# A change to a kernel

A Trainium2 kernel in raw Bass. Each change is traced through the code before it is run; then its result is given, and at the end why.

## The inputs

From the reference program:

~~~python
D_MODEL = 2048
BATCH = 1
SEQ = 256
DEPTH = 1
DN_HEADS = 8
DN_DK = 128
DN_DV = 128
CONV_W = 4
RET_HEADS = 8
RET_DK = 64
RET_DV = 128
CHUNK = 64
ROPE_BASE = 10000.0
N_KEYS = 128
N_EXPERTS = N_KEYS * N_KEYS
PK_HEADS = 8
PK_DQ = 256
PK_TOPK = 16
TOK_BLOCK = 128
PLE_DIM = 256
EPS = 1e-6
DN_QK = DN_HEADS * DN_DK
DN_V = DN_HEADS * DN_DV
CONV_CH = 2 * DN_QK + DN_V
RET_QK = RET_HEADS * RET_DK
RET_V = RET_HEADS * RET_DV
D_MIX = DN_V + RET_V
SPLIT_SIZES = (CONV_CH, DN_V, DN_HEADS, DN_HEADS, RET_QK, RET_QK, RET_V, RET_V)
IN_COLS = CONV_CH + DN_V + 2 * DN_HEADS + 2 * RET_QK + 2 * RET_V
kernel_name = "hybrid_deltanet_retention_peer_block"
_drawn_inputs = setup_inputs
def setup_inputs(seed: int = 0) -> dict:
    key = jax.random.key(seed)
    ks = jax.random.split(key, 24)
    f32 = jnp.float32
    def nrm(k, shape, scale):
        return jax.random.normal(k, shape, f32) * scale
    def gain(k, shape):
        return 1.0 + 0.02 * jax.random.normal(k, shape, f32)
    L = DEPTH
    x = nrm(ks[0], (BATCH, SEQ, D_MODEL), 1.0)
    p = nrm(ks[1], (L, BATCH, SEQ, PLE_DIM), 1.0)
    positions = (jax.random.randint(ks[2], (BATCH, 1), 0, 1024, dtype=jnp.int32)
                 + jnp.arange(SEQ, dtype=jnp.int32)[None, :])
    norm_mix = gain(ks[3], (L, D_MODEL))
    w_in = nrm(ks[4], (L, D_MODEL, IN_COLS), D_MODEL ** -0.5)
    conv_w = nrm(ks[5], (L, CONV_CH, CONV_W), CONV_W ** -0.5)
    a_log = jnp.log(jax.random.uniform(ks[6], (L, DN_HEADS), f32, 1.0, 16.0))
    dt = jnp.exp(jax.random.uniform(ks[7], (L, DN_HEADS), f32, math.log(1e-3), math.log(1e-1)))
    dt_bias = dt + jnp.log(-jnp.expm1(-dt))
    dn_norm = gain(ks[8], (L, DN_DV))
    ret_gn_w = gain(ks[9], (L, RET_V))
    ret_gn_b = nrm(ks[10], (L, RET_V), 0.02)
    w_out = nrm(ks[11], (L, D_MIX, D_MODEL), D_MIX ** -0.5)
    norm_ffn = gain(ks[12], (L, D_MODEL))
    w_pq = nrm(ks[13], (L, D_MODEL, PK_HEADS * PK_DQ), D_MODEL ** -0.5)
    sub_keys = nrm(ks[14], (L, PK_HEADS, 2, N_KEYS, PK_DQ // 2), (PK_DQ // 2) ** -0.5)
    expert_u = nrm(ks[15], (L, N_EXPERTS, D_MODEL), D_MODEL ** -0.5)
    expert_v = nrm(ks[16], (L, N_EXPERTS, D_MODEL), PK_HEADS ** -0.5)
    norm_ple = gain(ks[17], (L, D_MODEL))
    w_ple_gate = nrm(ks[18], (L, D_MODEL, D_MODEL), D_MODEL ** -0.5)
    w_ple_proj = nrm(ks[19], (L, PLE_DIM, D_MODEL), PLE_DIM ** -0.5)
    norm_final = gain(ks[20], (D_MODEL,))
    return {"x": x, "p": p, "positions": positions, "norm_mix": norm_mix, "w_in": w_in,
            "conv_w": conv_w, "a_log": a_log, "dt_bias": dt_bias, "dn_norm": dn_norm,
            "ret_gn_w": ret_gn_w, "ret_gn_b": ret_gn_b, "w_out": w_out, "norm_ffn": norm_ffn,
            "w_pq": w_pq, "sub_keys": sub_keys, "expert_u": expert_u, "expert_v": expert_v,
            "norm_ple": norm_ple, "w_ple_gate": w_ple_gate, "w_ple_proj": w_ple_proj,
            "norm_final": norm_final}
def setup_inputs(seed=0):
    import zlib
    import numpy as np
    out = dict(_drawn_inputs(seed))
    spreads = {}
    factors = {'dn_norm': 11.183,
     'ret_gn_w': 11.174,
     'ret_gn_b': 11.436,
     'norm_ffn': 7.489,
     'norm_ple': 64.0,
     'norm_final': 8.27}
    for name, (base, spread) in spreads.items():
        noise = np.random.default_rng([zlib.crc32(name.encode()), seed]).standard_normal(out[name].shape)
        drawn = base * np.exp(spread * noise) if base else spread * noise
        out[name] = __import__('jax').numpy.asarray(drawn.astype(out[name].dtype))
    for name, factor in factors.items():
        out[name] = (out[name] * factor).astype(out[name].dtype)
    return out
~~~

## The kernel

This version passes the check below. Parts that the changes do not touch are left out, as marked.

~~~python
from contextlib import ExitStack
import numpy as np
import concourse.bass as bass
from concourse import mybir
F32 = mybir.dt.float32
F32R = mybir.dt.float32r
BF16 = mybir.dt.bfloat16
I32 = mybir.dt.int32
U32 = mybir.dt.uint32
ALU = mybir.AluOpType
ACT = mybir.ActivationFunctionType
AX_X = mybir.AxisListType.X
ds = bass.ds
P = 128
SEQ = 256
TB = SEQ // P
D = 2048
# ... lines 18 to 21 left out
CONV_CH = 3 * DN_HEADS * DK
CONV_W = 4
N_KEYS = 128
PK_HEADS = 8
TOPK = 16
# ... lines 27 to 33 left out
WEIGHINGS = TB * PK_HEADS // WEIGH_UNITS
# ... lines 35 to 37 left out
LAST_WEIGH = WEIGH_TILES * (WEIGHINGS - 1) + GATE_TILES
SPREAD = 512
G_CHUNKS = 4
G_BLOCKS = N_KEYS // G_CHUNKS
# ... lines 42 to 57 left out
FEW = 32
MANY = SEQ - FEW
FEW_GROUPS = P // FEW
FEW_STEPS = PK_HEADS * TOPK // FEW_GROUPS
FEW_FROM = P - FEW
# ... lines 63 to 67 left out
PQ_CHUNKS = PK_HEADS * 2
T_U = T_PQ + 2 * PQ_CHUNKS
CHUNKS = N_KEYS
T_V = T_U + 2 * CHUNKS
T_PLE = T_V + 2 * CHUNKS
# ... lines 73 to 86 left out
def shape_consts():
# ... lines 88 to 94 left out
    keep[:, C_TOKEN:C_TOKEN + TB] = i[:, None] + P * np.arange(TB)[None, :]
    mix = np.zeros((P, C_MIX), np.float32)
    for level in range(LEVELS):
        a, b = i[:, None] >> level, i[None, :] >> level
        mix[:, C_LEVEL + level * P:C_LEVEL + (level + 1) * P] = (a == b + 1) & (b % 2 == 0)
    mix[:, C_NEGA:C_NEGA + P] = np.where(i[:, None] > i[None, :], 0.0, MASKED)
    mix[:, C_NEGD:C_NEGD + P] = np.where(i[None, :] >= i[:, None], 0.0, MASKED)
    log_gamma = np.log1p(-np.exp2(-5.0 - np.arange(RET_HEADS)))
    rel = (i[None, :] - i[:, None]).astype(np.float64)
    for h in range(RET_HEADS):
        near = np.where(rel >= 0, np.exp(np.maximum(rel, 0) * log_gamma[h]), 0.0)
        far = np.exp((rel + P) * log_gamma[h])
        d = np.concatenate([near, far, near], axis=1) * RET_DK ** -0.5
        mix[:, C_RETD + h * 3 * P:C_RETD + (h + 1) * 3 * P] = d
# ... lines 109 to 115 stand in the diff
        def sem(name):
            return ctx.enter_context(nc.semaphore(name))
        arena = sb("arena", [P, CHUNKS * SEQ])
        raw = sb("raw", [P, RAW, TILE])
        hi = sb("hi", [P, SPLIT, TILE], F32R)
        lo = sb("lo", [P, SPLIT, TILE], F32R)
        act_pair = sb("act_pair", [P, DC, 2 * SEQ], F32R)
# ... lines 123 to 130 stand in the diff
        gate_in_sb = sb("gate_in_sb", [P, 2, G_CHUNKS * SEQ])
        ab_col = sb("ab_col", [8, 4])
        stat = sb("stat", [P, 16])
        warm = sb("warm", [P, 1])
        one = sb("one", [P, 2])
        few_stat = sb("few_stat", [P, 1])
        ps = ctx.enter_context(nc.psum_tensor("ps", [P, 8, 512], F32))
        ident = keep[:, C_IDENT:C_IDENT + P]
        iota = keep[:, C_IOTA:C_IOTA + P]
        small = gate_in_sb[:].rearrange("p a b -> p (a b)")
        gb, tmp8, gate_t = small[:, 0:SEQ], small[:, SEQ:2 * SEQ], small[:, 2 * SEQ:3 * SEQ]
        dn_w, ones_m = small[:, 768:896], small[:, 896:1024]
        diag = small[:, 1024:1024 + TB * P].rearrange("p (b n) -> p b n", b=TB)
        place = small[:, 1280:1536].bitcast(U32).rearrange("p (u r) -> p u r", u=16)
        gates_out = small[:, 1536:1792].rearrange("p (u r) -> p u r", u=16)
        zeros = stage[:, 1, :].bitcast(F32)
        ids = small[:, 0:2 * P].bitcast(U32).rearrange("p (q u r) -> p q u r", q=2, u=PK_HEADS)
        stages = [stage[:, 0, 0:2 * MANY], stage[:, 1, 0:2 * MANY], act_pair[:, 0, 0:2 * MANY], act_pair[:, 1, 0:2 * MANY]]
# ... lines 149 to 158 left out
        qkv = region(8192, 24, SEQ)
        rqk = region(14336, 8, SEQ)
        rows = region(16384, ROW_GROUPS, TB, 512)
        conv_in = region(0, 2, SEQ)
        conv_y = region(22528, 2, SEQ)
# ... lines 164 to 167 left out
        pos_i = region(24160, SEQ).bitcast(I32)
# ... lines 169 to 177 left out
        def few_slot(n, q):
            if n < FEW_STEPS:
                return q, n + 1
            m = 2 * (n - FEW_STEPS) + q
            return m % FEW_SLOTS, m // FEW_SLOTS + 1 + (FEW_STEPS if m % FEW_SLOTS < 2 else 0)
# ... lines 183 to 185 left out
        def load_tile(sp, n, slot, src, first=False):
            if not first:
                sp.wait_ge(lo_ready, n - RAW + 1)
            sp.dma_start(raw[:, slot, :], src).then_inc(weights_landed[slot], 16)
# ... lines 190 to 205 left out
        def pair_tile(pe, n, use, k, out_ap, turn=None, tokens=SEQ):
            def first_tokens(x):
                return x if tokens == SEQ else x.rearrange("p (h t) -> p h t", h=2)[:, :, 0:tokens]
# ... lines 209 to 223 left out
        def row_tile(pe, n, use, k, outs, last=7, turn=None, first_d=0):
            pe.wait_ge(hi_ready, n + 1)
            for tb in range(TB):
                for k2 in range(2):
                    if turn is not None and tb == 0:
                        wait_turned(pe, turn, 2 * k + k2, 4)
                    w, d, t = hi[:, use, k2 * 512:(k2 + 1) * 512], 2 * k + k2, slice(tb * P, tb * P + P)
# ... lines 231 to 247 left out
        def square(act, h, tb, part, parts):
            n = D // parts
            c = slice(part * n, (part + 1) * n)
            act.activation(squares_out[:, tb, c], h[:, tb, c], ACT.Square,
                           accum_out=stat[:, tb * parts + part:tb * parts + part + 1]).then_inc(squares_summed, 1)
        def warm_root(act):
            act.activation(warm[:], one[:, 1:2], ACT.Sqrt)
        def act_root(act, n):
            act.wait_ge(mean_ready, n + 1)
            act.activation(stat[:, 12:14], stat[:, 10:12], ACT.Sqrt).then_inc(root_ready, 1)
        def dve_scale(dve, n, parts, summed):
            dve.wait_ge(squares_summed, summed)
            sums = stat[:, 0:2]
            if parts > 1:
                sums = stat[:, 8:10]
                dve.tensor_reduce(sums, stat[:, 0:2 * parts].rearrange("p (b c) -> p b c", b=2), AX_X, ALU.add)
                dve.drain()
            dve.tensor_scalar(stat[:, 10:12], sums, 1.0 / D, EPS, ALU.mult, ALU.add).then_inc(mean_ready, 1)
            dve.wait_ge(root_ready, n + 1)
            dve.reciprocal(stat[:, 14:16], stat[:, 12:14])
# ... lines 268 to 270 left out
        def dve_norm(dve, n, parts, summed):
            dve_scale(dve, n, parts, summed)
            for tb in range(TB):
                e = dve.tensor_scalar(diag[:, tb], ident, stat[:, 14 + tb:15 + tb], None, ALU.mult)
# ... lines 275 to 277 left out
        def turned_rows(d, half):
            bank = d // 2 if half is None else 4 + d // 2 if half == 0 else d // 2 - 4
            return ps[:, bank, (d % 2) * SEQ:(d % 2 + 1) * SEQ]
# ... lines 281 to 337 left out
        sin_t, cos_t = region(3072, SEQ), region(3328, SEQ)
        angle, turns = region(3584, SEQ), region(3840, SEQ)
        rot = region(4096, 4, 2, SEQ)
        rot_tmp = region(6144, 4, 2, SEQ)
# ... lines 342 to 367 left out
        query_t = region(12288, PQ_CHUNKS, SEQ)
# ... lines 369 to 372 left out
        cand, cand_work = region(27136, TOPK, TOPK), region(27392, TOPK * TOPK)
        picked = region(27648, 2, TOPK, TOPK)
        key_top, key_index = region(28160, 2, TOPK), region(28192, 2, TOPK).bitcast(U32)
        key_index_f = region(28224, 2, TOPK)
        best, best_index = region(28256, TOPK), region(28272, TOPK).bitcast(U32)
        best_index_f, ranks_f = region(28288, TOPK), region(28320, 2, TOPK)
        best_all = region(22528, 16, TOPK)
        picks_all = region(22784, 2, 16, TOPK)
        gates3, place_f = region(23296, 16, TOPK), region(23600, WEIGH_UNITS, TOPK)
        gate_sum = region(23552, 16)
        experts = region(0, CHUNKS, MANY)
        few_part = keep[:, C_IOTA:C_IOTA + 2 * FEW_STEPS]
        x_few, few_rows = region(CHUNKS * MANY, D), region(CHUNKS * SEQ - D, D)
        few_sum = x_few
        few_slots = [few_rows[:, 0:TILE], few_rows[:, TILE:D], region(4608, TILE), region(4608 + TILE, TILE)]
        v_cols = [small[:, 0:8 * MANY].rearrange("p (b t) -> p b t", b=8), region(CHUNKS * MANY - 2048, 8, MANY)]
        selector_few = region(16384, P)
        ids_f = region(23600 + 64, 2, PK_HEADS, TOPK)
        ple = region(12288, TB, D)
        p_rows = region(4096, 2, SEQ)
        gate_sig = region(17408, 2, TB, 512)
        final_w = region(20480, D)
        final = region(24576, TB, D)
        keys_landed, scores_done, scores_ready = sem("keys_landed"), sem("scores_done"), sem("scores_ready")
        expert_bank, gates_in, gates_exp, gates_ready = (sem("expert_bank"), sem("gates_in"), sem("gates_exp"),
                                                         sem("gates_ready"))
        pre_ready, zeros_ready, map_cleared, gates_placed = sem("pre_ready"), sem("zeros_ready"), sem("map_cleared"), [sem(f"gates_placed{b}") for b in range(TB)]
        map_landed, gated = [sem(f"map_landed{b}") for b in range(2)], sem("gated")
        stage_hi_ready, stage_lo_ready = sem("stage_hi_ready"), sem("stage_lo_ready")
        h_back, p_landed, final_landed = sem("h_back"), sem("p_landed"), sem("final_landed")
        sigmoid_ready, out_ready, out_stored = (sem("sigmoid_ready"), [sem(f"out_ready{b}") for b in range(TB)],
                                                sem("out_stored"))
        p_hi_ready, p_lo_ready, weighted, scale_ready = (sem("p_hi_ready"), sem("p_lo_ready"), sem("weighted"),
                                                         sem("scale_ready"))
        gate_scale_ready = sem("gate_scale_ready")
# ... lines 408 to 413 stand in the diff
        ps2 = ps[:].rearrange("p (b c) n -> p b (c n)", c=2)
        spread = ps[:, 4:8, :].rearrange("p b (c t) -> p (b c) t", c=2)
        qkv2 = region(8192, 8, 512)
        neg_a = mixc[:, C_NEGA:C_NEGA + P].unsqueeze(1)
        neg_d = mixc[:, C_NEGD:C_NEGD + P].unsqueeze(1)
        level_mask = mixc[:, 0:LEVELS * P].rearrange("p (l n) -> p l n", l=LEVELS)
        ret_decay = mixc[:, C_RETD:].rearrange("p (h n) -> p h n", h=RET_HEADS)
        one_c, eps_c = one[:, 0:1], one[:, 1:2]
        trig_k, trig_p = region(6144, SEQ), region(6400, SEQ)
        def channel(what, g, j):
            b = g // 2
            return qkv[:, 8 * what + 4 * (g % 2) + j, b * P:(b + 1) * P]
        def half_of(x, level, odd):
# ... lines 427 to 435 left out
        def rotate(eng, at, x):
            x1, x2 = rqk[:, 2 * at:2 * at + 2], rqk[:, 2 * at + 2:2 * at + 4]
            sin_b, cos_b = (t.unsqueeze(1).broadcast_to([P, 2, SEQ]) for t in (sin_t, cos_t))
            t1, t2 = rot_tmp[:, at], rot_tmp[:, at + 1]
# ... lines 440 to 443 left out
            return eng.tensor_tensor(rot[:, at + x], t1, t2, ALU.add if x else ALU.subtract)
# ... lines 445 to 456 left out
        def _(sp):
            for tb in range(TB):
                sp.dma_start(xh[:, tb], x[tb * P:(tb + 1) * P, :]).then_inc(x_landed[tb], 16)
            sp.dma_start(keep[:], keep_c).then_inc(keep_landed, 16)
            sp.dma_start(ncol[:], norm_cols).then_inc(keep_landed, 16)
            for k in range(RAW):
                load_tile(sp, k, k, w_in_cols[k], first=True)
            sp.dma_start(conv_w, conv_cols).then_inc(conv_landed, 16)
            def stream(base, source, start, stop):
                with sp.Fori(start, stop) as i:
                    for k in range(RAW):
                        n, slot, _, _ = tile_at(base, i, RAW, k)
                        load_tile(sp, n, slot, source[ds(i * RAW + k, 1)].rearrange("a p f -> (a p) f"))
            stream(0, w_in_cols, 1, T_ROW // RAW)
            stream(T_ROW, w_in_rows, 0, (T_OUT - T_ROW) // RAW)
            sp.wait_ge(zeros_ready, 1)
            sp.dma_start(gate_map.rearrange("(p a f) o -> p a (f o)", p=P, f=SPREAD),
                         zeros.unsqueeze(1).broadcast_to([P, CHUNKS * MANY // SPREAD, SPREAD])).then_inc(map_cleared, 16)
            stream(T_OUT, w_out, 0, (T_PQ - T_OUT) // RAW)
            stream(T_PQ, w_pq, 0, (T_U - T_PQ) // RAW)
            stream(T_U, expert_u, 0, (T_V - T_U) // RAW)
            map_blocks = gate_map.rearrange("(p j f) o -> j p (f o)", p=P, f=G_CHUNKS * MANY)
            def load_map(j, buf):
                sp.dma_start(gate_in_sb[:, buf, 0:G_CHUNKS * MANY], map_blocks[ds(j, 1)].rearrange("a p f -> (a p) f")
                             ).then_inc(map_landed[buf], 16)
            v_tiles = v_table.rearrange("(p c) (h f) -> h c p f", c=CHUNKS, h=2)
            def value_block(j, half=0, moved=0):
                for k in range(RAW):
                    n, slot, _, _ = tile_at(T_V + CHUNKS * half, j, RAW, k)
# ... lines 486 to 492 stand in the diff
                for buf in range(2):
                    value_block(2 * m + buf)
                    sp.wait_ge(gated, 2 * m + buf + 1)
                    load_map(2 * m + buf + 2, buf)
            for buf in range(2):
                value_block(G_BLOCKS - 2 + buf)
            for start, stop, moved in SECOND_ORDER:
                with sp.Fori(start, stop) as m:
                    value_block(m, half=1, moved=moved)
            stream(T_PLE, w_ple, 0, 1)
            stream(T_GATE, w_gate, 0, (T_END - T_GATE) // RAW)
            for tb in (1, 0):
                sp.wait_ge(out_ready[tb], 2)
                sp.dma_start(out[tb * P:(tb + 1) * P, :], final[:, tb]).then_inc(out_stored, 16)
            sp.wait_ge(out_stored, 16 * TB)
        @block.scalar
        def _(act):
# ... lines 510 to 532 left out
            with act.Fori(1, CONV_CHUNKS // 4) as i:
# ... lines 534 to 537 left out
            act.dma_start(dn_w, dn_norm.partition_broadcast(P)).then_inc(consts_landed, 16)
            act.dma_start(mixed[:, 0, 0:1024], ret_gn_w.partition_broadcast(P)).then_inc(consts_landed, 16)
            act.dma_start(mixed[:, 1, 0:1024], ret_gn_b.partition_broadcast(P)).then_inc(consts_landed, 16)
            act.dma_start(pos_i, positions.partition_broadcast(P)).then_inc(consts_landed, 16)
            with act.Fori(CONV_CHUNKS // 4, CONV_CHUNKS // 2) as i:
# ... lines 543 to 546 left out
            with act.Fori(CONV_CHUNKS // 2 + 1, AB_ROUND + 1) as i:
# ... lines 548 to 550 left out
            with act.Fori(AB_ROUND + 1, IN_CHUNKS // 2) as i:
# ... lines 552 to 569 left out
            with act.Fori(0, 8) as p:
# ... lines 571 to 612 left out
            with act.Fori(2, LEVELS) as level:
# ... lines 614 to 627 left out
            for b in range(TB):
                act.wait_ge(o_mean, b + 1)
                heads = slice(8 * b, 8 * b + 8)
# ... lines 631 to 641 left out
                    for k, step in after.items():
                        if n % 8 == k and n > 8:
                            step(n // 8 - 1)
            def square_group(g, before):
                act.wait_ge(taken, before + g + 1)
                for tb in range(TB):
                    square(act, xh, tb, g, 4)
            group_rounds(T_OUT, {3: lambda g: square_group(g, TAKEN_OUT - 4)})
            for k in range(2):
                round_tile(act, *tile_at(T_PQ, 0, 4, k))
            warm_root(act)
            square_group(3, TAKEN_OUT - 4)
            act.wait_ge(h_ready, 1)
            act.dma_start(h_spill.rearrange("(b p) d -> p b d", p=P), xh).then_inc(h_spilled, 16)
# ... lines 656 to 662 stand in the diff
                for tb in range(TB):
                    act.wait_ge(scores_done, TB * q + tb + 1)
                    act.activation(scores_quad[:, q, :, tb], ps[:, score_bank(q, tb), :].rearrange("p (j n) -> p j n", j=2),
                                   ACT.Copy).then_inc(scores_ready, 1)
            for i in range(1, PQ_CHUNKS // 2):
                for k in range(4):
                    round_tile(act, *tile_at(T_PQ, i, 4, k))
                    if k == 1 and i >= 3 and i % 2 == 1:
                        copy_scores(i // 2 - 1)
            act.wait_ge(h_spilled, 16)
            act.sem_inc(expert_bank, 2)
            def gelu_chunk(c, parity):
                hold(act, "act", pre_ready, c + 1)
                act.activation(experts[:, ds(c, 1), :], pre[:, parity:parity + 1, :], ACT.Gelu).then_inc(expert_bank, 1)
            def expert_round(i, first=False):
                for c in range(2):
                    for k in range(2):
                        round_tile(act, *tile_at(T_U, i, 4, 2 * c + k))
                    if not first:
                        gelu_chunk(2 * i + c - 2, c)
                    elif c == 0:
                        copy_scores(3)
            expert_round(0, first=True)
            for w in range(WEIGHINGS):
                units = slice(WEIGH_UNITS * w, WEIGH_UNITS * (w + 1))
                act.wait_ge(gates_in, w + 1)
                act.activation(gates3[:, units], gates3[:, units], ACT.Exp).then_inc(gates_exp, 1)
                if w > 0:
                    expert_round(WEIGH_ROUNDS * w)
                if w < WEIGHINGS - 1:
                    with act.Fori(WEIGH_ROUNDS * w + 1, WEIGH_ROUNDS * (w + 1)) as i:
                        expert_round(i)
            FEW_ROUND = LAST_WEIGH // 4 + 2
# ... lines 696 to 718 stand in the diff
                    hold(act, "act", lo_used, T_V + v - 3)
                act.activation(stages[c][:, 0:MANY].unsqueeze(1), experts[:, ds(4 * r + c, 1), :],
                               ACT.Copy).then_inc(stage_hi_ready, 1)
            def value_round(half, i, here, following, first=False):
                for c in range(4):
                    v = CHUNKS * half + 4 * i + c
                    round_tile(act, T_V + v, c % RAW, c % SPLIT, T_V // RAW + CHUNKS // RAW * half + i)
                    if first and c < 2:
                        gelu_chunk(CHUNKS - 2 + c, c)
                    if c < 4 - AHEAD:
                        stage_chunk(v + AHEAD, here, c + AHEAD)
                    elif following is not None:
                        if half == 0 and c == 4 - AHEAD and i is not G_BLOCKS - 1:
# ... lines 732 to 737 left out
            with act.Fori(1, G_BLOCKS - 1) as i:
                value_round(0, i, i, i + 1)
            value_round(0, G_BLOCKS - 1, G_BLOCKS - 1, SECOND_ORDER[0][2])
            with act.Fori(0, 3) as i:
# ... lines 742 to 744 left out
            act.activation(few_act[:], few_act[:], ACT.Gelu).then_inc(few_gelu, 1)
            with act.Fori(4, 7) as i:
                value_round(1, i, i - 4, i - 3)
            value_round(1, 7, 3, 8)
            with act.Fori(8, CHUNKS // 8) as i:
                value_round(1, i, i, i + 1)
            act.wait_ge(stage_lo_ready, CHUNKS + CHUNKS // 2)
            act.dma_start(xh, h_spill.rearrange("(b p) d -> p b d", p=P)).then_inc(h_back, 16)
            act.dma_start(p_rows, p_t).then_inc(p_landed, 16)
            with act.Fori(CHUNKS // 8, G_BLOCKS - 1) as i:
# ... lines 755 to 759 left out
            act.wait_ge(stage_lo_ready, 2 * CHUNKS)
            act.dma_start(final_w, norm_final.partition_broadcast(P)).then_inc(final_landed, 16)
# ... lines 762 to 777 left out
            def sigmoid_group(g, parity):
                act.wait_ge(lo_used, T_GATE + 8 * g + 8)
                act.wait_ge(taken, TAKEN_PLE + g - 1)
                for tb in range(TB):
                    e = act.activation(gate_sig[:, parity, tb], gate_banks(parity)[:, tb], ACT.Sigmoid,
                                       scale=stat[:, 14 + tb:15 + tb])
# ... lines 784 to 791 left out
            act.activation(final[:, 0, 0:1536], final[:, 0, 0:1536], ACT.Copy, scale=stat[:, 14:15]).then_inc(out_ready[0], 1)
        @block.vector
        def _(dve):
# ... lines 795 to 803 left out
            def convolve(c, parity):
# ... lines 805 to 811 left out
                for s in range(1, CONV_W):
                    dve.drain()
                    e = dve.scalar_tensor_tensor(y[:, s:], src[:, 0:SEQ - s], conv_w[:, ds(4 * c + 3 - s, 1)],
# ... lines 815 to 827 left out
            with dve.Fori(2, CONV_CHUNKS // 2) as i:
# ... lines 829 to 835 left out
            with dve.Fori(CONV_CHUNKS // 2 + 1, AB_ROUND + 1) as i:
                chunk_round(0, i, lambda i, c: take_rqk(2 * i + c - 1, 1 - c))
            ab_rest(1)
            with dve.Fori(AB_ROUND + 1, IN_CHUNKS // 2) as i:
# ... lines 840 to 854 left out
            def gates_first():
                dve.tensor_copy(selector, ident[0:8, 0:8].unsqueeze(2).broadcast_to([8, 8, P])).then_inc(selector_ready, 1)
                dve.tensor_copy(tmp8[0:64, :], ps[0:64, 4, 0:SEQ]).then_inc(ab_copied, 1)
# ... lines 858 to 885 left out
            def invert_roots(p):
                dve.wait_ge(qk_root, p + 1)
                dve.reciprocal(roots[:, 0:SEQ], roots[:, 0:SEQ])
            def normalise(p):
                dve.reciprocal(roots[:, SEQ:], roots[:, SEQ:])
# ... lines 891 to 1024 left out
            def o_mean_square(b):
                heads = slice(8 * b, 8 * b + 8)
# ... lines 1027 to 1034 left out
            def o_scale(b):
                heads = slice(8 * b, 8 * b + 8)
# ... lines 1037 to 1069 left out
            with dve.Fori(1, 2) as i:
# ... lines 1071 to 1082 left out
            with dve.Fori(1, PQ_CHUNKS // 4) as i:
                chunk_round(T_PQ, i, lambda i, c: take_query(2 * i + c - 1, 1 - c))
            def take_pre(c, parity):
                dve.wait_ge(lo_used, T_U + 2 * c + 2)
                dve.wait_ge(expert_bank, c + 1)
                dve.tensor_reduce(pre[:, parity, :], both_halves(U_BANK + parity)[:, 0:MANY, :], AX_X,
# ... lines 1089 to 1094 left out
            def choose(unit, tile):
# ... lines 1096 to 1119 left out
                    dve.tensor_tensor(cand, key_top[:, 0].unsqueeze(2).broadcast_to([P, TOPK, TOPK]),
                                      key_top[:, 1].unsqueeze(1).broadcast_to([P, TOPK, TOPK]), ALU.add)
# ... lines 1122 to 1130 left out
                    dve.tensor_scalar(ranks_f[:, 0], best_index_f, 1.0 / TOPK, -(TOPK - 1) / (2 * TOPK), ALU.mult, ALU.add)
# ... lines 1132 to 1136 left out
                    dve.scalar_tensor_tensor(ranks_f[:, 1], ranks_f[:, 0], -float(TOPK), best_index_f, ALU.mult, ALU.add)
                    dve.drain()
                    tile(8)
                    dve.tensor_tensor(picked, iota[:, 0:TOPK].unsqueeze(1).unsqueeze(1).broadcast_to([P, 2, TOPK, TOPK]),
                                      ranks_f.unsqueeze(3).broadcast_to([P, 2, TOPK, TOPK]), ALU.is_equal)
                    dve.drain()
                    tile(9)
                    dve.tensor_tensor(picked, picked, key_index_f.unsqueeze(2).broadcast_to([P, 2, TOPK, TOPK]), ALU.mult)
                    dve.drain()
                    tile(10)
                    for k in range(2):
                        dve.tensor_reduce(picks_all[:, k, ds(unit, 1), :], picked[:, k], AX_X, ALU.add)
                    dve.drain()
                    tile(11)
            def plain(start, stop):
                with dve.Fori(start // 2, stop // 2) as i:
# ... lines 1153 to 1156 left out
            def weigh(w):
                units = slice(WEIGH_UNITS * w, WEIGH_UNITS * (w + 1))
                first = (LAST_WEIGH - WEIGH_TILES * (WEIGHINGS - 1 - w) - GATE_TILES) // 2
                top_first = best_all[:, units, 0:1].broadcast_to([P, WEIGH_UNITS, TOPK])
                dve.tensor_tensor(gates3[:, units], best_all[:, units], top_first, ALU.subtract).then_inc(gates_in, 1)
                for tb in range(TB):
                    dve.tensor_scalar(place_f[:, tb::TB], picks_all[:, 1, units][:, tb::TB], float(MANY),
                                      keep[:, C_TOKEN + tb:C_TOKEN + tb + 1], ALU.mult, ALU.add)
                dve.drain()
                dve.scalar_tensor_tensor(place_f, picks_all[:, 0, units], float(N_KEYS * MANY), place_f, ALU.mult, ALU.add)
# ... lines 1167 to 1179 left out
                dve.tensor_tensor(gates_out[:, units], gates3[:, units],
                                  gate_sum[:, 0:WEIGH_UNITS].unsqueeze(2).broadcast_to([P, WEIGH_UNITS, TOPK]), ALU.mult)
                dve.drain().then_inc(gates_ready, 1)
            def query_tile(u, k):
                n = PQ_CHUNKS + UNIT_TILES * 2 // 3 * u + 2 * (k // 3) + k % 3
                if k % 3 < 2:
                    rest_tile(dve, *tile_at(T_PQ, 0, 4, n)[:3])
                    if n % 2 == 1:
                        take_query(n // 2 - 1, (n // 2 - 1) % 2)
            dve.wait_ge(scores_ready, TB)
            for u in range(WEIGH_UNITS):
                choose(u, lambda k: query_tile(u, k))
            rest_tile(dve, *tile_at(T_U, 0, 4, 0)[:3])
            take_query(PQ_CHUNKS - 1, 1)
            weigh(0)
            dve.wait_ge(scores_ready, 8)
            for w in range(1, WEIGHINGS):
# ... lines 1197 to 1204 stand in the diff
                dve.drain()
            dve.tensor_copy(ids, ids_f).then_inc(ids_ready, 1)
# ... lines 1207 to 1213 stand in the diff
                                         ALU.mult).then_inc(x_few_ready, 1)
                plain(FEW_CHUNK + 2 * q, FEW_CHUNK + 2 * q + 2)
            plain(FEW_CHUNK + 4, CHUNKS)
            def apply_gates(j):
                dve.wait_ge(map_landed[j % 2], 16 * (j // 2) + 16)
                a = experts[:, ds(G_CHUNKS * j, G_CHUNKS), :]
                dve.tensor_tensor(a, a, gate_in_sb[:, j % 2, 0:G_CHUNKS * MANY].rearrange("p (c t) -> p c t", c=G_CHUNKS),
                                  ALU.mult).then_inc(gated, 1)
            def few_half(n, q):
                r, c = n % FEW_STEPS, slice(TILE * q, TILE * (q + 1))
                slot, landed = few_slot(n, q)
                rows_in = few_slots[slot]
                dve.wait_ge(few_landed[slot], 16 * landed)
                if n < FEW_STEPS:
                    e = dve.tensor_tensor_reduce(rows_in, rows_in, x_few[:, c], 1.0, 0.0, ALU.mult, ALU.add,
                                                 few_part[:, 2 * r + q:2 * r + q + 1])
                elif r == 0:
                    e = dve.tensor_scalar(few_sum[:, c], rows_in, few_act[:, 0:1], None, ALU.mult)
                else:
                    e = dve.scalar_tensor_tensor(few_sum[:, c], rows_in, few_act[:, r:r + 1], few_sum[:, c],
                                                 ALU.mult, ALU.add)
                e.then_inc(few_done, 1)
            def few_sums():
                dve.drain()
                dve.tensor_reduce(few_act[:], few_part.rearrange("p (r q) -> p r q", q=2), AX_X,
# ... lines 1239 to 1245 stand in the diff
            def few_work(half, i, c):
                at = 16 * half * 8 + 4 * i + c
                if at in FEW_AT:
                    FEW_AT[at]()
            FEW_AT = {}
            FEW_U_FROM, FEW_U_TO, FEW_V_FROM, FEW_V_TO = 2, 140, 147, 253
            for k, (n, q) in enumerate(halves_u):
                FEW_AT[FEW_U_FROM + k * (FEW_U_TO - FEW_U_FROM) // len(halves_u)] = lambda n=n, q=q: few_half(n, q)
            FEW_AT[FEW_U_TO] = few_sums
            FEW_AT[FEW_V_FROM - 1] = few_weigh
            for k, (n, q) in enumerate(halves_v):
                FEW_AT[FEW_V_FROM + k * (FEW_V_TO - FEW_V_FROM) // len(halves_v)] = lambda n=n, q=q: few_half(n, q)
            def stage_rest(v):
                p, c = v % CHUNKS // 4, v % 4
                r = p if v < CHUNKS else p + next(moved for start, stop, moved in SECOND_ORDER if start <= p < stop)
                dve.wait_ge(stage_hi_ready, v + 1)
                dve.tensor_tensor(stages[c][:, MANY:2 * MANY].unsqueeze(1), experts[:, ds(4 * r + c, 1), :],
                                  stages[c][:, 0:MANY].unsqueeze(1).bitcast(F32), ALU.subtract).then_inc(stage_lo_ready, 1)
            def value_tile(half, i, c):
                v = CHUNKS * half + 4 * i + c
                rest_tile(dve, T_V + v, c % RAW, c % SPLIT)
                if v + AHEAD < 2 * CHUNKS:
                    stage_rest(v + AHEAD)
            def take_half(half):
                dve.wait_ge(lo_used, T_V + CHUNKS * (half + 1))
                for b in range(8):
                    dve.tensor_reduce(v_cols[half][:, b], ps[:, b, 0:2 * MANY].rearrange("p (h t) -> p t h", h=2), AX_X,
# ... lines 1273 to 1276 left out
            for j in range(G_BLOCKS):
                for c in range(4):
                    if c == 1 and j + 1 < G_BLOCKS:
                        if j == G_BLOCKS - 2:
                            dve.wait_ge(expert_bank, CHUNKS + 2)
                        apply_gates(j + 1)
                    value_tile(0, j, c)
                    if j == 0 and c == 0:
                        take_pre(CHUNKS - 1, 1)
                    few_work(0, j, c)
            for i in range(CHUNKS // 4):
# ... lines 1288 to 1298 left out
            dve.memset(selector_few[:, 0:FEW_FROM], 0.0)
            dve.tensor_reduce(selector_few[:, FEW_FROM:P], ident.rearrange("p (g s) -> p s g", g=FEW_GROUPS), AX_X,
# ... lines 1301 to 1338 left out
            for tb in (1, 0):
                dve.scalar_tensor_tensor(final[:, tb, 1536:], xh[:, tb, 1536:], stat[:, 14 + tb:15 + tb], final_w[:, 1536:],
                                         ALU.mult, ALU.mult).then_inc(out_ready[tb], 1)
                if tb == 1:
                    dve.wait_ge(weighted, 3)
                    dve.tensor_scalar(final[:, 1, 0:1536], final[:, 1, 0:1536], stat[:, 15:16], None,
                                      ALU.mult).then_inc(out_ready[1], 1)
        @block.gpsimd
        def _(pool):
# ... lines 1348 to 1377 left out
            for x in range(2):
                rotate(pool, 2, x).then_inc(k_rotated, 1)
            pool.wait_ge(rows_silu, 2)
            z = rows[:, 0:2].rearrange("p g b c -> p (g b c)").rearrange("p (n d) -> p n d", d=P)
            pool.tensor_tensor(z, z, dn_w.unsqueeze(1).broadcast_to([P, 16, P]), ALU.mult).then_inc(z_weighted, 1)
            meet(pool)
            pool.wait_ge(map_cleared, 16)
            for w in range(WEIGHINGS):
                pool.wait_ge(gates_ready, w + 1)
                for unit in range(WEIGH_UNITS * w, WEIGH_UNITS * (w + 1)):
                    if unit >= TB:
                        pool.wait_ge(gates_placed[unit % TB], 16 * TOPK * (unit // TB))
                    for r in range(TOPK):
                        n = P if unit % TB == 0 else FEW_FROM
# ... lines 1392 to 1398 stand in the diff
                for q in range(2):
                    slot, _ = few_slot(n, q)
                    m = 2 * (n - FEW_STEPS) + q
                    if m >= FEW_SLOTS:
                        pool.wait_ge(few_done, 2 * n + q - FEW_SLOTS + 1)
                    elif m >= 2:
                        pool.wait_ge(stage_lo_ready, CHUNKS + 14)
                    elif n >= 1:
                        pool.wait_ge(few_done, 2 * n + q - 1)
                    pool.indirect_dma_start(few_slots[slot], None, table.rearrange("e (h f) -> (e h) f", h=2),
                                            bass.IndirectOffsetOnAxis(ap=few_index[:, q, r:r + 1], axis=0)
                                            ).then_inc(few_landed[slot], 16)
            pool.wait_ge(final_landed, 16)
            for g in range(3):
                pool.wait_ge(taken, TAKEN_PLE + g + 1)
                c = slice(512 * g, 512 * (g + 1))
# ... lines 1415 to 1417 left out
        def _(pe):
# ... lines 1419 to 1422 left out
            def pair_chunk(base, i, c, turn=None, bank=0, between=None, tokens=SEQ):
# ... lines 1424 to 1430 left out
            def ab_products(half):
                pe.wait_ge(ab_hi_ready, half + 1)
                pe.wait_ge(ab_lo_ready, half + 1)
                for d8 in range(8):
                    d, o = 8 * half + d8, ps[0:64, 4, 0:SEQ]
# ... lines 1436 to 1439 left out
            for start, stop in ((1, AB_ROUND), (AB_ROUND, IN_CHUNKS // 2)):
                with pe.Fori(start, stop) as i:
# ... lines 1442 to 1447 left out
            def row_groups(base, count, taken_before, turn=None, between=None, bank=0):
# ... lines 1449 to 1458 left out
                with pe.Fori(1, count // 2) as i:
# ... lines 1460 to 1480 left out
            for h in range(RET_HEADS):
# ... lines 1482 to 1485 left out
                g, rowsl = h // 4, slice(HALF * (h % 4), HALF * (h % 4 + 1))
                for m, (c0, c1), at in ((0, (0, SEQ), 0), (1, (P, SEQ), SEQ)):
                    for x12 in range(2):
                        mm = pe.matmul(ps[:, h, at:at + c1 - c0], rot[rowsl, 2 + x12, g, m * P:(m + 1) * P],
# ... lines 1490 to 1607 left out
            def expert_round(i):
                for c in range(2):
                    if not (isinstance(i, int) and i == 0):
                        pe.wait_ge(pre_ready, 2 * i + c - 1)
                    pair_chunk(T_U, i, c, bank=U_BANK, tokens=MANY,
                               between=(lambda: score_keys(3)) if isinstance(i, int) and c == 0 else None)
            expert_round(0)
            with pe.Fori(1, CHUNKS // 2) as i:
                expert_round(i)
            def value_round(half, i, first=False):
                for c in range(4):
                    v, use = CHUNKS * half + 4 * i + c, c % SPLIT
                    pe.wait_ge(hi_ready, T_V + v + 1)
                    pe.wait_ge(stage_lo_ready, v + 1)
                    for b in range(8):
                        if first and c == 0 and half == 1:
                            pe.wait_ge(v_taken, b + 1)
                        if first and c == 0 and half == 0 and b >= U_BANK:
                            pe.wait_ge(pre_ready, CHUNKS - 1 + b - U_BANK)
                        mm = pe.matmul(ps[:, b, 0:2 * MANY], hi[:, use, b * P:(b + 1) * P], stages[c],
# ... lines 1628 to 1630 left out
                    for b in range(8):
                        mm = pe.matmul(ps[:, b, 0:MANY], lo[:, use, b * P:(b + 1) * P], stages[c][:, 0:MANY],
                                       start=False, stop=False, skip_group_check=True)
                    mm.then_inc(lo_used, 1)
            def expert_rows(half):
                pe.wait_ge(v_taken, 8 + (4 if half == 0 else 8))
                for tb in range(TB):
                    if tb == 1:
                        pe.wait_ge(selector_few_ready, 1)
                        pe.wait_ge(few_done, 4 * FEW_STEPS)
                        for q in range(2):
                            c = slice(TILE * half + 512 * q, TILE * half + 512 * (q + 1))
                            pe.matmul(ps[:, 4 * half + 2 + q, :], selector_few, few_sum[:, c], start=True, stop=False,
                                      skip_group_check=True)
                    n = P if tb == 0 else FEW_FROM
# ... lines 1646 to 1654 left out
            for half in range(2):
                value_round(half, 0, first=True)
                with pe.Fori(1, CHUNKS // 4) as i:
# ... lines 1658 to 1670 left out
_OUTS = [((1, SEQ, D), "float32")]
def kernel(**inputs):
# ... lines 1673 to 1686 left out
    at = _np.cumsum([0, CONV_CH, 1024, 8, 8, 512, 512, 1024, 1024])
    conv, z, ga, gb, rq, rk, rv, rg = (w_in[:, at[i]:at[i + 1]] for i in range(8))
# ... lines 1689 to 1693 left out
    u = a["expert_u"][0].reshape(N_KEYS, N_KEYS, 2, 8, P)
    arrays = {
# ... lines 1696 to 1701 left out
        "expert_u": u.transpose(1, 2, 4, 3, 0).reshape(2 * CHUNKS, P, TILE),
# ... lines 1703 to 1706 left out
        "p_t": a["p"][0, 0].reshape(SEQ, 2, P).transpose(2, 1, 0),
        "positions": a["positions"][0],
        "norm_ffn": a["norm_ffn"][0],
        "keep_c": keep_c,
        "mix_c": mix_c,
        "norm_cols": _np.stack([by_column(a[k][0]) for k in ("norm_mix", "norm_ffn", "norm_ple")], axis=1),
        "conv_cols": a["conv_w"][0].reshape(CONV_CHUNKS, P, CONV_W).transpose(1, 0, 2).reshape(P, -1),
        "sub_keys_t": a["sub_keys"][0].reshape(2 * PK_HEADS, N_KEYS, P).transpose(2, 0, 1),
        "ab_cols": _np.stack([a["a_log"][0], a["dt_bias"][0]], axis=1),
        "dn_norm": a["dn_norm"][0],
        "ret_gn_w": a["ret_gn_w"][0],
        "ret_gn_b": a["ret_gn_b"][0],
        "norm_final": a["norm_final"],
    }
    arrays = {"in_" + k: _np.ascontiguousarray(v) for k, v in arrays.items()}
    nc = _bacc.Bacc("TRN2", target_bir_lowering=False, num_devices=1)
    args = [nc.dram_tensor(k, v.shape, _mybir.dt.from_np(v.dtype), kind="ExternalInput").ap()
            for k, v in arrays.items()]
# ... lines 1725 to 1732 stand in the diff
    return r.results[0]["out_0"].reshape(1, SEQ, D)
~~~

## The check

Each version is built for the chip and then run in the instruction-level simulator with its race detector on. The run must end, and the outputs must be finite and agree with the reference within bounds. A version can fail by a data race, a semaphore race, a deadlock, NaN or inf, wrong values, a read of memory that it has not written, or a refusal by the build. The simulator fills memory that was never written with NaN and refuses most reads of bytes that still belong to an earlier tile.

## Change 1, to the kernel above

~~~diff
--- before.py
+++ after.py
@@ -109,7 +109,7 @@
     return keep, mix
 def build(nc, x, w_in_cols, w_in_rows, w_ab, w_out, w_pq, expert_u, u_table, v_table, w_gate, w_ple, p_t,
           positions, norm_ffn, keep_c, mix_c, norm_cols, conv_cols, sub_keys_t, ab_cols, dn_norm, ret_gn_w,
-          ret_gn_b, norm_final, out, h_spill, gate_map, few_ids, few_gates, few_scales):
+          ret_gn_b, norm_final, out, h_spill, gate_map, few_picks, few_scales):
     with ExitStack() as ctx:
         def sb(name, shape, dt=F32):
             return ctx.enter_context(nc.sbuf_tensor(name, shape, dt))
@@ -123,8 +123,8 @@
         act_hi, act_lo = act_pair[:, :, 0:SEQ], act_pair[:, :, SEQ:2 * SEQ]
         pre = sb("pre", [P, 2, MANY])
         stage = sb("stage", [P, 2, 2 * SEQ], F32R)
-        few_index = sb("few_index", [P, 2, FEW_STEPS], U32)
-        few_gate = sb("few_gate", [P, FEW_STEPS])
+        few_pick = sb("few_pick", [P, 3, FEW_STEPS], U32)
+        few_index, few_gate = few_pick[:, 0:2], few_pick[:, 2].bitcast(F32)
         few_act = sb("few_act", [P, FEW_STEPS])
         keep = sb("keep", [P, C_KEEP])
         ncol = sb("ncol", [P, 3, DC])
@@ -408,6 +408,7 @@
         few_scaled, ids_ready, few_written, few_read = (sem("few_scaled"), sem("ids_ready"), sem("few_written"),
                                                         sem("few_read"))
         few_rows_in, x_few_ready, few_landed = sem("few_rows_in"), sem("x_few_ready"), [sem(f"few_landed{b}") for b in range(FEW_SLOTS)]
+        scales_written = sem("scales_written")
         few_done, few_pre, few_gelu = sem("few_done"), sem("few_pre"), sem("few_gelu")
         v_taken, rows_done, selector_few_ready = sem("v_taken"), sem("rows_done"), sem("selector_few_ready")
         psg = ps[:].rearrange("p b (j n) -> p b j n", j=4)
@@ -486,7 +487,7 @@
                     load_tile(sp, n, slot, v_tiles[half][ds((j + moved) * RAW + k, 1)].rearrange("a p f -> (a p) f"))
             for tb in range(TB):
                 sp.wait_ge(gates_placed[tb], 16 * PK_HEADS * TOPK)
-            sp.wait_ge(few_written, 16 * 3)
+            sp.wait_ge(few_written, 16 * 2)
             for buf in range(2):
                 load_map(buf, buf)
             with sp.Fori(0, G_BLOCKS // 2 - 1) as m:
@@ -656,7 +657,7 @@
             act_root(act, 1)
             act_turn(act, 2, 1)
             act.wait_ge(few_scaled, 1)
-            act.dma_start(few_scales, stat[FEW_FROM:P, 15:16]).then_inc(few_written, 16)
+            act.dma_start(few_scales, stat[FEW_FROM:P, 15:16]).then_inc(scales_written, 16)
             for k in range(2, 4):
                 round_tile(act, *tile_at(T_PQ, 0, 4, k))
             def copy_scores(q):
@@ -696,23 +697,27 @@
             with act.Fori(LAST_WEIGH // 4, FEW_ROUND) as i:
                 expert_round(i)
             act.wait_ge(ids_ready, 1)
-            act.dma_start(few_ids, ids[FEW_FROM:P]).then_inc(few_written, 16)
-            act.dma_start(few_gates, gates_out.rearrange("p (h b) r -> p h b r", b=TB)[FEW_FROM:P, :, TB - 1, :]
+            act.dma_start(few_picks[:, 0:2], ids[FEW_FROM:P]).then_inc(few_written, 16)
+            act.dma_start(few_picks[:, 2].bitcast(F32),
+                          gates_out.rearrange("p (h b) r -> p h b r", b=TB)[FEW_FROM:P, :, TB - 1, :]
                           ).then_inc(few_written, 16)
-            with act.Fori(FEW_ROUND, FEW_ROUND + 6) as i:
-                expert_round(i)
-            act.wait_ge(few_written, 16 * 3)
-            def by_group(x):
-                return x.rearrange("(g s) n -> g s n", g=FEW_GROUPS)
+            act.wait_ge(scales_written, 16)
+            for g in range(FEW_GROUPS):
+                at = slice(g * FEW, (g + 1) * FEW)
+                expert_round(FEW_ROUND + g)
+                act.dma_start(x_few[at], h_spill[MANY:SEQ, :]).then_inc(few_rows_in, 16)
+                act.dma_start(few_stat[at], few_scales).then_inc(few_read, 16)
+            expert_round(FEW_ROUND + 4)
+            act.dma_start(few_rows, norm_ffn.partition_broadcast(P)).then_inc(few_rows_in, 16)
+            expert_round(FEW_ROUND + 5)
+            act.wait_ge(few_written, 16 * 2)
             for g in range(FEW_GROUPS):
                 at = slice(g * FEW, (g + 1) * FEW)
                 picks = slice(g * FEW_STEPS, (g + 1) * FEW_STEPS)
-                act.dma_start(few_index[at], few_ids.rearrange("s q h r -> s q (h r)")[:, :, picks]).then_inc(few_read, 16)
-                act.dma_start(few_gate[at], few_gates.rearrange("s h r -> s (h r)")[:, picks]).then_inc(few_read, 16)
-                act.dma_start(few_stat[at], few_scales).then_inc(few_read, 16)
-                act.dma_start(x_few[at], h_spill[MANY:SEQ, :]).then_inc(few_rows_in, 16)
-            act.dma_start(few_rows, norm_ffn.partition_broadcast(P)).then_inc(few_rows_in, 16)
-            with act.Fori(FEW_ROUND + 6, CHUNKS // 2) as i:
+                act.dma_start(few_pick[at], few_picks.rearrange("s q h r -> s q (h r)")[:, :, picks]).then_inc(few_read, 16)
+                if g % 2 == 1:
+                    expert_round(FEW_ROUND + 6 + g // 2)
+            with act.Fori(FEW_ROUND + 8, CHUNKS // 2) as i:
                 expert_round(i)
             def stage_chunk(v, r, c, first=False):
                 if not first:
@@ -1197,8 +1202,8 @@
                 with dve.Fori(0, WEIGH_UNITS) as u:
                     choose(WEIGH_UNITS * w + u, lambda k: expert_tile(w, u, k))
                 weigh(w)
-            few_picks = picks_all.rearrange("p k (h b) r -> p k h b r", b=TB)[:, :, :, TB - 1, :]
-            dve.scalar_tensor_tensor(ids_f[:, 0], few_picks[:, 0], float(N_KEYS), few_picks[:, 1], ALU.mult, ALU.add)
+            few_chosen = picks_all.rearrange("p k (h b) r -> p k h b r", b=TB)[:, :, :, TB - 1, :]
+            dve.scalar_tensor_tensor(ids_f[:, 0], few_chosen[:, 0], float(N_KEYS), few_chosen[:, 1], ALU.mult, ALU.add)
             dve.drain()
             for q in range(2):
                 dve.tensor_scalar(ids_f[:, 1 - q], ids_f[:, 0], 2.0, 1.0 - q, ALU.mult, ALU.add)
@@ -1207,7 +1212,7 @@
             FEW_CHUNK = CHUNKS - 8
             plain(LAST_WEIGH // 2, FEW_CHUNK)
             dve.wait_ge(few_rows_in, 16 * (FEW_GROUPS + 1))
-            dve.wait_ge(few_read, 16 * 3 * FEW_GROUPS)
+            dve.wait_ge(few_read, 16 * 2 * FEW_GROUPS)
             for q in range(2):
                 c = slice(TILE * q, TILE * (q + 1))
                 dve.scalar_tensor_tensor(x_few[:, c], x_few[:, c], few_stat[:], few_rows[:, c], ALU.mult,
@@ -1239,7 +1244,7 @@
                                   ALU.add).then_inc(few_pre, 1)
             def few_weigh():
                 dve.wait_ge(few_gelu, 1)
-                dve.tensor_tensor(few_act[:], few_act[:], few_gate[:], ALU.mult)
+                dve.tensor_tensor(few_act[:], few_act[:], few_gate, ALU.mult)
                 dve.drain()
             halves_u = [(n, q) for n in range(FEW_STEPS) for q in range(2)]
             halves_v = [(n, q) for n in range(FEW_STEPS, 2 * FEW_STEPS) for q in range(2)]
@@ -1392,7 +1397,7 @@
                         pool.indirect_dma_start(
                             gate_map, bass.IndirectOffsetOnAxis(ap=place[0:n, unit, r:r + 1], axis=0),
                             gates_out[0:n, unit, r:r + 1], None, compute_op=ALU.add).then_inc(gates_placed[unit % TB], 16)
-            pool.wait_ge(few_read, 16 * 3 * FEW_GROUPS)
+            pool.wait_ge(few_read, 16 * 2 * FEW_GROUPS)
             pool.wait_ge(x_few_ready, 2)
             for n in range(2 * FEW_STEPS):
                 r, table = n % FEW_STEPS, u_table if n < FEW_STEPS else v_table
@@ -1725,8 +1730,7 @@
     args.append(nc.dram_tensor("out_0", (SEQ, D), F32, kind="ExternalOutput").ap())
     args.append(nc.dram_tensor("h_spill", (SEQ, D), F32, kind="Internal").ap())
     args.append(nc.dram_tensor("gate_map", (P * CHUNKS * MANY, 1), F32, kind="Internal").ap())
-    args.append(nc.dram_tensor("few_ids", (FEW, 2, PK_HEADS, TOPK), U32, kind="Internal").ap())
-    args.append(nc.dram_tensor("few_gates", (FEW, PK_HEADS, TOPK), F32, kind="Internal").ap())
+    args.append(nc.dram_tensor("few_picks", (FEW, 3, PK_HEADS, TOPK), U32, kind="Internal").ap())
     args.append(nc.dram_tensor("few_scales", (FEW, 1), F32, kind="Internal").ap())
     build(nc, *args)
     r = _run(nc, [arrays], core_ids=[0])
~~~

### Trace

1. The hunks, in order.
- `build` takes `few_picks` in place of `few_ids` and `few_gates`.
- SBUF `few_pick [P,3,FEW_STEPS]` U32 replaces two tensors, with views `few_index` and `few_gate`.
- New semaphore `scales_written`.
- SP's wait on `few_written` falls from 48 to 32.
- The `few_scales` store now increments `scales_written`.
- The ACT block is reordered: two stores into `few_picks`, earlier loads of `x_few`, `few_stat` and `few_rows`, unrolled rounds, then four `few_pick` loads.
- The DVE local `few_picks` becomes `few_chosen`.
- DVE and Pool wait for `few_read` at `16 * 2 * FEW_GROUPS`.
- `few_weigh` uses `few_gate` without `[:]`.
- One DRAM tensor (32,3,8,16) replaces two.

2. Arguments and names. The old signature ended `gate_map, few_ids, few_gates, few_scales`; the new one ends `gate_map, few_picks, few_scales`, and the appended tensors are `gate_map`, `few_picks`, `few_scales` in that order. The DVE function no longer assigns `few_picks`, and ACT's function does not assign it in printed lines, so ACT's `few_picks` is the parameter. Positions match.

3. Shapes. FEW = 32, FEW_GROUPS = 4, FEW_STEPS = 8*16/4 = 32.
- `few_picks[:, 0:2]` is [32,2,8,16], and `ids[FEW_FROM:P]` is [32,2,8,16], both U32.
- `few_picks[:, 2].bitcast(F32)` is [32,8,16], and the `gates_out` view with `TB - 1` fixed is [32,8,16] F32. There is no cast, which matters because the Trainium skill ties casting DMAs to the GpSimd queue while these are issued from ACT. The bitcast keeps 4-byte elements.
- Load: `few_pick[at]` is [32,3,32]; the source rearranged to "s q (h r)" and cut by `picks` is [32,3,32]. For g=0 picks are 0..31, for g=3 they are 96..127. Partitions come from dim 0 alone.
- `few_index[:, q, r:r+1]` is [128,1] U32, planes 0 and 1. `few_gate` is [128,32] F32, plane 2, the same shape as `few_act`.
SBUF bytes per partition: 64*4 + 32*4 = 384 before, 96*4 = 384 after.

4. Does each `few_pick` load read bytes already in DRAM? Both stores increment `few_written` by 16, and nothing else printed does now. ACT executes `act.wait_ge(few_written, 16 * 2)` before the first load. Two full DMAs give exactly 32, so both planes have landed. The ids store follows `wait_ge(ids_ready, 1)`, and `ids_ready` rides on the DVE copy into `ids`; the `gates_out` writes precede it on DVE, with `dve.drain().then_inc(gates_ready, 1)` inside `weigh`. The sources are finished.

5. Do the earlier `few_stat` loads precede the scales? `act.wait_ge(scales_written, 16)` stands before the loop, and the one store increments that semaphore to 16. `few_scales` is complete before any of the four reads.

6. Is SP's lower threshold safe? The SP wait protects `gate_in_sb`: `ids` lies at small columns 0..255 and `gates_out` at 1536..1791, both overwritten by `load_map`. The readers are exactly the two stores still counted in `few_written`. The scales store reads `stat`, outside `gate_in_sb`.
Could DVE rewrite `stat` column 15 while that store is reading? DVE waits for `few_read` 128, whose few_stat loads are issued after ACT's wait on `scales_written`. Later norms on DVE are therefore ordered behind the store.

7. Counts. `few_read`: four `few_stat` loads and four `few_pick` loads, 8*16 = 128; both waits ask 16*2*4 = 128. `few_rows_in`: four `x_few` loads and `few_rows`, 5*16 = 80; the wait asks 16*5 = 80. Several DMAs share each semaphore, and the skill warns that partial counts may mix, but every wait is on the full total, so only completion of all meets it.

8. The riskiest shift is early writes into the arena. `x_few` is columns 128*224 = 28672..30719, and `few_rows` is 30720..32767. Before, they were issued six rounds later. Who may still use those columns?
- `gelu_chunk` writes `experts`, which ends at 28672.
- The printed choose buffers end with `ranks_f` at 28320+32 = 28352.
- Lines 369 to 372, which may place the score buffers, are left out. Scores are written by ACT's `copy_scores`, the last in `expert_round(0)`, and are consumed by DVE `choose`, whose last call precedes `ids_ready`.
- ACT waits for `ids_ready` before the new loads, and that wait also stood before the old ones. DVE does only `plain` between there and its wait, and `take_pre` reads PSUM and writes `pre`.
- PE in those rounds reads `hi`, `lo` and activations.
No printed access to these columns falls in the six rounds gained.
The source `h_spill` is also settled: `act.wait_ge(h_spilled, 16)` came long before.

9. Round coverage. Old: FEW_ROUND..+5 in a loop, then +6..63. New: g = 0..3 gives +0..+3, then +4, +5, then g=1 gives +6, g=3 gives +7, then `Fori(FEW_ROUND + 8, 64)`. Every round occurs once. Integer indices were already used by `expert_round(WEIGH_ROUNDS * w)`, so `tile_at`, `hold` and `ds` take them.
Each round feeds tiles and gelus in the same order; inserted DMAs carry no wait.

10. Can ACT and DVE wait on each other? The last `few_pick` load pair is now issued after round FEW_ROUND+6, one round later than before. DVE waits for it after `plain(..., FEW_CHUNK)`, with FEW_CHUNK = 120. Round i gelus chunks 2i-2 and 2i-1, so FEW_ROUND+6 needs pre for chunk 2*FEW_ROUND+11.
FEW_ROUND is LAST_WEIGH//4 + 2, whose constants are left out. `query_tile` and the twelve `tile` calls suggest two units per weighing, eight weighings, and tiles per weighing somewhat above 24. At 28 and a gate count of 4, LAST_WEIGH = 200, FEW_ROUND = 52, and round 58 needs chunk 115; the following loop starts at 60. DVE's `plain` reaches tile 239, so tiles up to 4*58+3 = 235 are split before its wait, and chunk 115 is taken. A value of 32 per weighing would give FEW_ROUND = 59, and the old bound FEW_ROUND+6 = 65 would exceed 64, so it is excluded by the passing loop. The margin is a few chunks, and the cycle does not form at these sizes; the exact constant is not printed.

11. Readers after the loads. Pool waits for `few_read` 128 and `x_few_ready` 2 before `few_index` is read. `few_weigh` runs on DVE after DVE's own 128 wait, so `few_gate` is written. The slots that alias `few_rows` are gathered into only after `x_few_ready` 2, which follows the DVE reads of `few_rows`.

12. Weighing. No fault was reached. The riskiest new access is the early load of `x_few` and `few_rows` over arena columns 28672 up, closed by `act.wait_ge(ids_ready, 1)`. The remaining doubt is the unseen region lines and round constants. The forecast is that the version will pass.

Verdict before the run: it passes the check (chance of passing: 88 in 100).

### Result

The version passed the check. It also gave the right result on a Trainium2 chip.

## Why change 1 passed

A near version failed with a data race:

~~~text
RaceCondition: Single-core race (core 0)
READ(few_scales) without proper synchronization with prior op WRITE(few_scales) that updates few_written to 16, but this READ only waited on few_written >= 0. Both are SDMA packets (numbered per (queue, engine) ring, over the whole run, in the order their producers registered them): prior is packets on HWDGE queue of Activation (qActDynamicHW) engines 0,1,2,3,4,5,6,7,8,9,10,11,12,13,14,15 (#10 on engine 0); current is packets on HWDGE queue of Activation (qActDynamicHW) engines 0,1,2,3,4,5,6,7,8,9,10,11,12,13,14,15 (#14 on engine 0): same ring (engine 0), but no packet from #10 up to (not incl [cut]
[cut]
~~~

From that version to this one:

~~~diff
--- before.py
+++ after.py
@@ -409,4 +409,5 @@
                                                         sem("few_read"))
         few_rows_in, x_few_ready, few_landed = sem("few_rows_in"), sem("x_few_ready"), [sem(f"few_landed{b}") for b in range(FEW_SLOTS)]
+        scales_written = sem("scales_written")
         few_done, few_pre, few_gelu = sem("few_done"), sem("few_pre"), sem("few_gelu")
         v_taken, rows_done, selector_few_ready = sem("v_taken"), sem("rows_done"), sem("selector_few_ready")
@@ -487,5 +488,5 @@
             for tb in range(TB):
                 sp.wait_ge(gates_placed[tb], 16 * PK_HEADS * TOPK)
-            sp.wait_ge(few_written, 16 * 3)
+            sp.wait_ge(few_written, 16 * 2)
             for buf in range(2):
                 load_map(buf, buf)
@@ -657,5 +658,5 @@
             act_turn(act, 2, 1)
             act.wait_ge(few_scaled, 1)
-            act.dma_start(few_scales, stat[FEW_FROM:P, 15:16]).then_inc(few_written, 16)
+            act.dma_start(few_scales, stat[FEW_FROM:P, 15:16]).then_inc(scales_written, 16)
             for k in range(2, 4):
                 round_tile(act, *tile_at(T_PQ, 0, 4, k))
@@ -701,4 +702,5 @@
                           gates_out.rearrange("p (h b) r -> p h b r", b=TB)[FEW_FROM:P, :, TB - 1, :]
                           ).then_inc(few_written, 16)
+            act.wait_ge(scales_written, 16)
             for g in range(FEW_GROUPS):
                 at = slice(g * FEW, (g + 1) * FEW)
@@ -709,5 +711,5 @@
             act.dma_start(few_rows, norm_ffn.partition_broadcast(P)).then_inc(few_rows_in, 16)
             expert_round(FEW_ROUND + 5)
-            act.wait_ge(few_written, 16 * 3)
+            act.wait_ge(few_written, 16 * 2)
             for g in range(FEW_GROUPS):
                 at = slice(g * FEW, (g + 1) * FEW)
~~~

The riskiest point is the moved load `act.dma_start(few_stat[at], few_scales).then_inc(few_read, 16)`. It now stands ahead of `act.wait_ge(few_written, 16 * 2)`, whose earlier form, `16 * 3`, had covered the scales store. The line that keeps it right is `act.wait_ge(scales_written, 16)`, just before the loop. Only the `few_scales` store increments that semaphore, so 16 means the store has landed.

The near version lacks that line. Its store still increments `few_written`, and `few_scales` is read into `few_stat` before ACT waits on `few_written`. The message names this pair: `READ(few_scales)` against `WRITE(few_scales)`, with the read having "only waited on few_written >= 0". Both are packets of the Activation queue and share a ring on engine 0, and the checker still demands a wait.

The DMA page of the Trainium skill states the same rule: placing two DMAs on one queue does not order a read after a write, and the reader's issue must wait for the full completion semaphore.

A separate semaphore also keeps the count unambiguous, because the ids and gates stores increment `few_written` too. `few_written` then totals 32, and the waits at `16 * 2` in SP and ACT match. What the near version does on a chip: not run.

The trace in hindsight. The forecast was right. Step 5 decided it: the sole store counted by `scales_written` lands before any `few_stat` load reads `few_scales`.

Step 6 is false in "The readers are exactly the two stores": Pool's indirect DMAs also read `gates_out`, and SP covers them with the `gates_placed` wait.

Step 8 is false in "issued six rounds later" and "six rounds gained". The old loads followed round FEW_ROUND+5; the new `x_few` loads follow +0 to +3 and `few_rows` follows +4, so they move up five, four, three, two and one rounds.

Step 8 rested on left-out region lines, and step 10 guessed LAST_WEIGH and units per weighing. The pass settles both doubts as far as the checker sees, without confirming the guessed constants.

To carry over. When a DMA load is moved ahead of a wait on a shared semaphore, check that another wait before it covers the store of the bytes it reads, with a count that cannot be reached without that store. Issue order on the same DMA queue does not replace that wait.
